# A change to a kernel

A Trainium2 kernel in raw Bass. Each change is traced through the code before it is run; then its result is given, and at the end why.

## The inputs

From the reference program:

~~~python
D_MODEL = 4096
BATCH = 1
SEQ = 256
DEPTH = 1
CHUNK = 64
PLE_DIM = 256
N_Q_HEADS = 32
N_KV_HEADS = 4
GROUP = N_Q_HEADS // N_KV_HEADS
HEAD_DIM = 64
D_ATTN = N_Q_HEADS * HEAD_DIM
D_KV = N_KV_HEADS * HEAD_DIM
WINDOW = 128
WINDOW_CHUNKS = WINDOW // CHUNK
D_CONV = D_MODEL // 2
CONV_WIDTH = 31
N_BRANCHES = 2
RMS_EPS = 1e-6
LN_EPS = 1e-5
D_IN = 3 * D_CONV + 2 * D_ATTN + 2 * D_KV
kernel_name = "hybrid_conformer_conv_swa_sink_block"
_drawn_inputs = setup_inputs
def setup_inputs(seed: int = 0) -> dict:
    key = jax.random.key(seed)
    ks = jax.random.split(key, 19)
    def nrm(k, shape, scale):
        return jax.random.normal(k, shape, jnp.float32) * scale
    return {
        "x": nrm(ks[0], (BATCH, SEQ, D_MODEL), 1.0),
        "p": nrm(ks[1], (DEPTH, BATCH, SEQ, PLE_DIM), 1.0),
        "w_in": nrm(ks[2], (DEPTH, D_MODEL, D_IN), D_MODEL ** -0.5),
        "b_in": nrm(ks[3], (DEPTH, D_IN), 0.02),
        "conv_w": nrm(ks[4], (DEPTH, CONV_WIDTH, D_CONV), CONV_WIDTH ** -0.5),
        "conv_b": nrm(ks[5], (DEPTH, D_CONV), 0.02),
        "conv_ln_g": 1.0 + nrm(ks[6], (DEPTH, D_CONV), 0.02),
        "conv_ln_b": nrm(ks[7], (DEPTH, D_CONV), 0.02),
        "attn_sinks": nrm(ks[8], (DEPTH, N_Q_HEADS), 1.0),
        "w_conv_out": nrm(ks[9], (DEPTH, D_CONV, D_MODEL), D_CONV ** -0.5),
        "w_attn_out": nrm(ks[10], (DEPTH, D_ATTN, D_MODEL), D_ATTN ** -0.5),
        "w_merge": nrm(ks[11], (DEPTH, D_MODEL, N_BRANCHES * D_MODEL), D_MODEL ** -0.5),
        "b_merge": nrm(ks[12], (DEPTH, N_BRANCHES * D_MODEL), 0.02),
        "w_out": nrm(ks[13], (DEPTH, D_MODEL, D_MODEL), D_MODEL ** -0.5),
        "pre_norm_g": 1.0 + nrm(ks[14], (DEPTH, D_MODEL), 0.02),
        "post_norm_g": 1.0 + nrm(ks[15], (DEPTH, D_MODEL), 0.02),
        "w_ple": nrm(ks[16], (DEPTH, PLE_DIM, D_MODEL), PLE_DIM ** -0.5),
        "w_ple_gate": nrm(ks[17], (DEPTH, D_MODEL, D_MODEL), D_MODEL ** -0.5),
        "ple_norm_g": 1.0 + nrm(ks[18], (DEPTH, D_MODEL), 0.02),
    }
def setup_inputs(seed=0):
    import zlib
    import numpy as np
    out = dict(_drawn_inputs(seed))
    spreads = {}
    factors = {'conv_ln_g': 15.259,
     'conv_ln_b': 15.903,
     'attn_sinks': 36.86,
     'b_merge': 8.0,
     'pre_norm_g': 2.871,
     'post_norm_g': 14.498,
     'ple_norm_g': 67.256,
     'b_in': 3.68,
     'conv_b': 6.01}
    for name, (base, spread) in spreads.items():
        noise = np.random.default_rng([zlib.crc32(name.encode()), seed]).standard_normal(out[name].shape)
        drawn = base * np.exp(spread * noise) if base else spread * noise
        out[name] = __import__('jax').numpy.asarray(drawn.astype(out[name].dtype))
    for name, factor in factors.items():
        out[name] = (out[name] * factor).astype(out[name].dtype)
    return out
~~~

## The kernel

This version passes the check below. Parts that the changes do not touch are left out, as marked.

~~~python
from contextlib import ExitStack
import numpy as np
import concourse.bass as bass
from concourse import mybir
F32 = mybir.dt.float32
F32R = mybir.dt.float32r
ALU = mybir.AluOpType
ACT = mybir.ActivationFunctionType
AX_X = mybir.AxisListType.X
P = 128
T = 256
D = 4096
DC = 2048
DKV = 256
PLE = 256
CHUNK = 64
NQ, NKV, HD = 32, 4, 64
TAPS = 31
RMS_EPS, LN_EPS = 1e-6, 1e-5
KT = D // P
KC = DC // P
CK = 4
GT = 2
# ... lines 24 to 29 stand in the diff
GD = D // GW
XB = 3
Y_EARLY = NC_
X1_FIRST = 2
UOFF = 2
CA0, CB0, CG0, Q0 = 0, DC, 2 * DC, 3 * DC
K0 = 4 * DC
AG0 = K0 + 2 * DKV
V_BIN, V_BM = 0, 84
V_PRE = V_BM + 64
# ... lines 40 to 42 left out
V_ALL = V_CW + 16 * TAPS
# ... lines 44 to 46 left out
CHUNK0, GROUP0 = {}, {}
_c = _g = 0
for _name, _groups, _chunks in STAGES:
    CHUNK0[_name], GROUP0[_name] = _c, _g
    _c, _g = _c + _chunks, _g + _groups
CHUNKS, GROUPS = _c, _g
# ... lines 53 to 56 left out
SUM_X = 1
# ... lines 58 to 62 left out
H0 = {"kv": 0, "q": 2, "ca": 2 + GA, "cb": 2 + 2 * GA, "ag": 2 + 3 * GA, "attn": 2 + 4 * GA, "cg": 2 + 4 * GA + GD,
      "conv": 2 + 5 * GA + GD}
Z0 = {"cb": 0, "ag": GA, "attn": 2 * GA, "cg": 2 * GA + GD, "conv": 3 * GA + GD, "gate": 3 * GA + 2 * GD}
def build(nc, xT, pT, vec, sinks, ident, ones, w_in, w_conv_out, w_attn_out, w_merge, w_out, w_ple, w_gate, outT):
    with ExitStack() as ctx:
# ... lines 68 to 75 left out
        feat = sb("feat", [P, KT, T], F32)
        vecs = sb("vecs", [P, V_ALL], F32)
        ones_sb = sb("ones_sb", [P, P], F32)
        t_lo = sb("t_lo", [P, GT, T], F32)
        s_buf = sb("s_buf", [P, GT, T], F32)
        g_buf = sb("g_buf", [P, GT, T], F32)
        sums = sb("sums", [P, GT, T], F32)
        rstd = sb("rstd", [P, T], F32)
        h_rstd = sb("h_rstd", [P, T], F32)
        with ExitStack() as u_ctx:
            x_blk = sb("x_blk", [P, XB, CK, T], F32, u_ctx)
            p_raw = sb("p_raw", [P, 2, T], F32, u_ctx)
            p_mov = sb("p_mov", [P, 2, 2, T], F32R, u_ctx)
        conv = sb("conv", [P, KC + UOFF, T], F32)
# ... lines 90 to 110 left out
        with ExitStack() as z_ctx:
            branch = sb("branch", [P, KC, 2, T], F32R, z_ctx)
# ... lines 113 to 120 left out
        ps_s = bank("ps_s", [P, 2 * T])
# ... lines 122 to 124 left out
        ones_landed, vec_landed, taps_landed, att_landed, kd_landed, p_landed = (
            sem(n) for n in ("ones_landed", "vec_landed", "taps_landed", "att_landed", "kd_landed", "p_landed"))
# ... lines 127 to 130 left out
        f_ready = sem("f_ready")
# ... lines 132 to 137 left out
        p_hi, p_ready = sem("p_hi"), sem("p_ready")
        u_done = sem("u_done")
        b_ready, b_hi, b_done = sem("b_ready"), sem("b_hi"), sem("b_done")
        y_done = sem("y_done")
        conv_init, conv_tap = sem("conv_init"), sem("conv_tap")
        ln_mean, ln_cent, ln_ready, ln_act = sem("ln_mean"), sem("ln_cent"), sem("ln_ready"), sem("ln_act")
        sum_in, sum_added, stat_done = sem("sum_in"), sem("sum_added"), sem("stat_done")
# ... lines 145 to 157 left out
        def _(sp):
# ... lines 159 to 199 left out
            sp.dma_start(p_raw[:], pT.rearrange("(k p) t -> p k t", p=P)).then_inc(p_landed, 16)
# ... lines 201 to 218 left out
        def _(pool):
            def clear(done):
                pool.wait_ge(stat_done, done)
                nc.gpsimd.memset(sums[:], 0.0).then_inc(sum_added, 1)
            def add(src, n):
                pool.wait_ge(sum_added, n)
                nc.gpsimd.tensor_tensor(sums[:], sums[:], src, ALU.add).then_inc(sum_added, 1)
            nc.gpsimd.memset(sums[:], 0.0).then_inc(sum_added, 1)
# ... lines 227 to 246 left out
            for i in range(ND):
# ... lines 248 to 250 left out
                nc.gpsimd.tensor_tensor(feat[:, r], feat[:, r], x_blk[:, i % XB], ALU.add).then_inc(x1_ready, 1)
# ... lines 252 to 254 left out
            for b in range(1, ND, 2):
                pool.wait_ge(o_step, b + 1)
                r = slice(CK * b, CK * b + CK)
                nc.gpsimd.tensor_tensor(e_ft[:, r], e_ft[:, r], feat[:, r], ALU.add).then_inc(o_ready[1], 1)
        @block.scalar
        def _(act):
            def split(c, dyn=0):
                act.wait_ge(w_landed[c % RING], dyn * 16 // RING + 16 * (c // RING + 1) if isinstance(dyn, int)
                            else dyn * (16 // RING) + 16 * (c // RING + 1))
# ... lines 264 to 277 stand in the diff
                    act.wait_ge(evacd, gdyn + g)
                nc.scalar.copy(t_lo[:], ps[:, 2 * (g % 2):2 * (g % 2) + 2, T:]).then_inc(lo_out, 1)
            def function(h, hdyn, dst, f, bias):
                act.wait_ge(scaled, hdyn + (h + 1))
                for a in range(GT):
                    last = nc.scalar.activation(dst[:, a], ps_z[:, a], f, bias=vecs[:, bass.ds(bias + a, 1)])
                last.then_inc(f_ready, 1)
            act.wait_ge(ones_landed, 16)
            nc.scalar.activation(rstd[:, 0:1], ones_sb[:, 0:1], ACT.Sqrt)
            def squares(b):
                act.wait_ge(x_landed[b], 16)
                for i in (2 * b, 2 * b + 1):
                    if i >= 2:
                        act.wait_ge(sum_added, SUM_X + i - 1)
                    nc.scalar.activation((s_buf, g_buf)[i % 2][:], x_in[:, 2 * i:2 * i + 2], ACT.Square).then_inc(sq_ready, 1)
            def xg_high(b):
                act.wait_ge(xg_ready, b + 1)
                nc.scalar.copy(mov[:, CK * b:CK * b + CK, 0], x_in[:, CK * b:CK * b + CK]).then_inc(xg_hi, 1)
            squares(0)
            split(0)
            xg_high(0)
            split(1)
# ... lines 300 to 321 stand in the diff
                        nk = P if c else CHUNK
                        if pos == ROW_MAX + STEP * c:
                            act.wait_ge(m_ready, n * NCH + (c + 1))
                            for u in range(4):
                                nc.scalar.activation(probs[:, u, 0:nk], score[u][:, 0:nk], ACT.Exp, bias=negm[:, u:u + 1],
                                                     scale=HD ** -0.5, accum_out=rowsum[:, u:u + 1])
                            nc.scalar.activation(esink[:], sdiff[:], ACT.Exp).then_inc(p_exp, 1)
                        if pos == TURNED + STEP * c:
                            act.wait_ge(t_done, n * NCH + (c + 1))
                            nc.scalar.copy(probs_t[0:nk], ps_t[0:nk]).then_inc(pt_ready, 1)
# ... lines 332 to 350 stand in the diff
                act.wait_ge(sum_added, i + SUM_MEAN)
                for a in range(2):
                    nc.scalar.activation(conv[:, bass.ds(i * 2 + a, 1)], conv[:, bass.ds(i * 2 + (a + UOFF), 1)], ACT.Identity,
                                         bias=vecs[:, bass.ds(i * 2 + (V_CB + a), 1)],
                                         scale=vecs[:, bass.ds(i * (2 * TAPS) + (V_CW + a * TAPS + TAPS - 1), 1)]
                                         ).then_inc(conv_init, 1)
                for jj in range(2):
                    c, g = CHUNK0["attn"] + jj * (ND + NC_), GROUP0["attn"] + 2 * jj
# ... lines 359 to 367 stand in the diff
                for a in range(GT):
# ... lines 369 to 377 stand in the diff
                    if i >= 2:
                        act.wait_ge(sum_added, SUM_LN + i - 1)
                    nc.scalar.activation((s_buf, g_buf)[i % 2][:], conv[:, 2 * i:2 * i + 2], ACT.Square).then_inc(sum_in, 1)
            def ln_root(pos):
# ... lines 382 to 384 left out
            splits(CHUNK0["cg"], hook=lambda i: (ln_squares(i), ln_root(i)))
# ... lines 386 to 388 left out
            with act.Fori(1, GA // 2) as n:
                for g in range(2):
                    splits(CHUNK0["cg"] + g * ND, n * (2 * ND))
                    conv_gate(n, g)
            def y_high(i):
                if i >= ND:
                    return
                act.wait_ge(y_done, GD + 2 * 2 * (i + 1))
                nc.scalar.copy(mov[:, CK * i:CK * i + CK, 0], feat[:, CK * i:CK * i + CK]).then_inc(y_hi, 1)
            def conv_out(j, late=None):
# ... lines 399 to 407 stand in the diff
            def out_group(g, j):
                half_out(GROUP0["out"] + g, j, CHUNK0["out"] + (g + 1) * ND, j * ND)
                act.wait_ge(evacd, j + (GROUP0["out"] + g + 1))
                act.wait_ge(sum_added, j + (SUM_OUT + g))
                nc.scalar.activation(s_buf[:], feat[:, bass.ds(j * GT + g * GT, GT)], ACT.Square).then_inc(sum_in, 1)
                act.wait_ge(sum_in, j + (KC // 2 + g + 1))
                for a in range(GT):
# ... lines 415 to 430 stand in the diff
                act.wait_ge(x1_ready, i + 1)
                nc.scalar.copy(mov[:, CK * i:CK * i + CK, 0], feat[:, CK * i:CK * i + CK]).then_inc(x1_hi, 1)
                if i + XB < ND:
                    act.dma_start(x_blk[:, i % XB], xT_v[:, CK * (i + XB):CK * (i + XB + 1)]).then_inc(xb_landed[i % XB], 16)
            for i in range(GD // 2):
                if i == X1_FIRST:
# ... lines 437 to 452 stand in the diff
                for a in range(GT):
# ... lines 454 to 460 stand in the diff
            with act.Fori(1, GD // 2 - 1) as n:
                for g in range(2):
                    splits(CHUNK0["gate"] + g * ND, n * (2 * ND))
                    gate_group(g, n * 2)
            for g in range(GD - 2, GD):
                splits(CHUNK0["gate"] + g * ND)
                gate_group(g, 0)
            act.wait_ge(norm_step, 3 * NORM_STEPS + 2)
            nc.scalar.activation(rstd[:], rstd[:], ACT.Sqrt).then_inc(root_ready, 1)
        @block.vector
        def _(dve):
            def split(c, dyn=0):
# ... lines 473 to 486 stand in the diff
                nc.vector.tensor_tensor(dst, ps[:, s:s + 2, 0:T], t_lo[:], ALU.add).then_inc(evacd, 1)
            def h_out(g, gdyn, dst):
                whole_out(g, gdyn, dst)
                dve.wait_ge(evacd, gdyn + (g + 1))
                nc.vector.tensor_tensor(dst, dst, over_tiles(GT, h_rstd), ALU.mult).then_inc(scaled, 1)
            def norm(k, n, eps, rstd=rstd):
                v, w = g_buf[:, 0], g_buf[:, 1]
                s = k * NORM_STEPS
                nc.vector.tensor_scalar(v, ps_s[:, 0:T], 1.0 / n, eps, ALU.mult, ALU.add).then_inc(norm_step, 1)
# ... lines 496 to 498 left out
                nc.vector.tensor_tensor(w, rstd[:], rstd[:], ALU.mult).then_inc(norm_step, 1)
                dve.wait_ge(norm_step, s + 3)
                nc.vector.scalar_tensor_tensor(out=w, in0=w, scalar=-0.5, in1=v, op0=ALU.mult, op1=ALU.mult).then_inc(norm_step, 1)
# ... lines 502 to 505 left out
            def low(dst, whole, high):
                return nc.vector.tensor_tensor(dst, whole, high.bitcast(F32), ALU.subtract)
            def over_tiles(k, rstd=rstd):
                return rstd[:].unsqueeze(1).to_broadcast([P, k, T])
            def gain(b):
                dve.wait_ge(sq_ready, 2 * b + 2)
                for t in range(CK * b, CK * b + CK):
                    last = nc.vector.tensor_scalar(x_in[:, t], x_in[:, t], vecs[:, V_PRE + t:V_PRE + t + 1], None, ALU.mult)
                last.then_inc(xg_ready, 1)
            dve.wait_ge(vec_landed, 16)
            gain(0)
            split(0)
# ... lines 518 to 528 stand in the diff
                    g = i - (2 * ND - 2)
                    h_out(g, 0, kv_t[:, GT * g:GT * g + GT])
                    dve.wait_ge(scaled, g + 1)
                    for a in range(GT * g, GT * g + GT):
# ... lines 533 to 543 stand in the diff
                nc.vector.tensor_copy(v_tok[:, 1:NCH, a * P:a * P + P], src[:, 1:NCH]).then_inc(vt_copied, 1)
            dve.wait_ge(att_landed, 32)
            nc.vector.tensor_scalar(nsink[:], sink[:], -1.0, None, ALU.mult).then_inc(vt_copied, 1)
# ... lines 547 to 549 left out
            dve.wait_ge(scaled, H0["ca"])
            with dve.Fori(0, NKV) as n:
# ... lines 552 to 556 left out
                nc.vector.tensor_copy(v_st[:, 1:NCH], v_tok[:, 1:NCH, bass.ds(n * HD, HD)]).then_inc(staged, 1)
                def head_out(c):
                    dve.wait_ge(pv_done, n * NCH + (c + 1))
                    nc.vector.tensor_scalar(feat[:, bass.ds(n * 4, 4), c * CHUNK:(c + 1) * CHUNK], ps_o[:, :, 0:CHUNK], 1.0, None,
                                            ALU.mult).then_inc(o_evacd, 1)
                def attention(pos):
                    for c in range(NCH):
                        nk = P if c else CHUNK
                        s, st = n * (4 * NCH), 4 * c
                        if pos == ROW_MAX + STEP * c:
                            dve.wait_ge(sc_done, n * NCH + (c + 1))
                            nc.vector.tensor_reduce(smax[:, 0:2], ps_sc[:, 0:2, 0:nk], AX_X, ALU.max)
                            nc.vector.tensor_reduce(smax[:, 2:4], ps_sc2[:, 0:2, 0:nk], AX_X, ALU.max).then_inc(att_step, 1)
                            dve.wait_ge(att_step, s + (st + 1))
                            nc.vector.scalar_tensor_tensor(out=negm[:], in0=smax[:], scalar=-(HD ** -0.5), in1=nsink[:, bass.ds(n, 1)],
                                                           op0=ALU.mult, op1=ALU.min).then_inc(att_step, 1)
                            dve.wait_ge(att_step, s + (st + 2))
                            nc.vector.tensor_tensor(sdiff[:], sink[:, bass.ds(n, 1)], negm[:], ALU.add).then_inc(m_ready, 1)
                        if pos == SCALED + STEP * c:
                            dve.wait_ge(p_exp, n * NCH + (c + 1))
                            nc.vector.tensor_tensor(denom[:], rowsum[:], esink[:], ALU.add).then_inc(att_step, 1)
# ... lines 578 to 580 left out
                            for u in range(4):
                                last = nc.vector.tensor_scalar(probs[:, u, 0:nk], probs[:, u, 0:nk], rden[:, u:u + 1], None, ALU.mult)
                            last.then_inc(p_norm, 1)
                        if pos == HEADS + STEP * c:
                            head_out(c)
                for g in range(2):
# ... lines 587 to 592 stand in the diff
            with dve.Fori(0, GA // 2) as n:
                for g in range(2):
# ... lines 595 to 616 stand in the diff
                    for at, j in taps:
                        if at != pos:
                            continue
                        lag = TAPS - 1 - j
                        for a in range(2):
# ... lines 622 to 625 left out
                            y = conv[:, bass.ds(i * 2 + a, 1), lag:T]
                            nc.vector.scalar_tensor_tensor(out=y, in0=conv[:, bass.ds(i * 2 + (a + UOFF), 1), 0:T - lag],
                                                           scalar=vecs[:, bass.ds(i * (2 * TAPS) + (V_CW + a * TAPS + j), 1)],
                                                           in1=y, op0=ALU.mult, op1=ALU.add).then_inc(conv_tap, 1)
                for jj in range(2):
                    base = jj * (ND + NC_)
                    c, g = CHUNK0["attn"] + base, GROUP0["attn"] + 2 * jj
# ... lines 633 to 652 stand in the diff
                    nc.vector.tensor_scalar(rstd[:], ps_s[:, 0:T], 1.0 / DC, None, ALU.mult).then_inc(ln_mean, 1)
                    dve.wait_ge(ln_mean, 1)
                for b in (2 * pos - 2, 2 * pos - 1) if 1 <= pos < 5 else ():
                    y = conv[:, 2 * b:2 * b + 2]
                    nc.vector.tensor_tensor(y, y, over_tiles(2), ALU.subtract).then_inc(ln_cent, 1)
                if pos == ND - 1:
                    dve.wait_ge(ln_cent, KC // 2)
                    dve.wait_ge(stat_done, 3)
# ... lines 661 to 669 left out
            def y_low(i):
# ... lines 671 to 673 left out
                r = slice(CK * i, CK * i + CK)
                low(mov[:, r, 1], feat[:, r], mov[:, r, 0]).then_inc(mov_ready, 1)
            def conv_out(j, late=None):
# ... lines 677 to 682 stand in the diff
                dve.wait_ge(evacd, gd + (g + 2))
                nc.vector.tensor_tensor(s_buf[:], s_buf[:], g_buf[:], ALU.mult).then_inc(y_done, 1)
# ... lines 685 to 703 stand in the diff
                    y = feat[:, CK * i:CK * i + CK]
                    nc.vector.tensor_tensor(y, y, over_tiles(CK), ALU.mult).then_inc(x1_part, 1)
            def x1_low(i):
                if 0 <= i < ND:
                    dve.wait_ge(x1_hi, i + 1)
                    r = slice(CK * i, CK * i + CK)
                    low(mov[:, r, 1], feat[:, r], mov[:, r, 0]).then_inc(mov_ready, 1)
            def x1(pos):
                if pos == X1_FIRST:
                    dve.wait_ge(stat_done, 4)
                    norm(2, D, RMS_EPS)
                    x1_scale(0)
                    x1_scale(1)
                elif pos > X1_FIRST:
                    x1_scale(pos - X1_FIRST + 1)
# ... lines 719 to 731 stand in the diff
            with dve.Fori(1, GD // 2 - 1) as n:
                for g in range(2):
                    splits(CHUNK0["gate"] + g * ND, n * (2 * ND))
                    gate_group(g, n * 2)
            for g in range(GD - 2, GD):
                splits(CHUNK0["gate"] + g * ND)
                gate_group(g, 0)
            dve.wait_ge(stat_done, 5)
            norm(3, D, RMS_EPS)
            dve.wait_ge(eg_ready, KT)
            for b in range(ND):
                r = slice(CK * b, CK * b + CK)
                nc.vector.tensor_tensor(e_ft[:, r], e_ft[:, r], over_tiles(CK), ALU.mult).then_inc(o_step, 1)
                if b % 2:
                    dve.wait_ge(o_step, b)
                    r = slice(CK * (b - 1), CK * b)
                    nc.vector.tensor_tensor(e_ft[:, r], e_ft[:, r], feat[:, r], ALU.add).then_inc(o_ready[0], 1)
        @block.tensor
        def _(pe):
            def products(c, dyn, g, operand, kt0, last_kt, i=0):
                slot, s = c % RING, 2 * (g % 2)
                for a in range(GT):
                    for k in range(CK):
# ... lines 755 to 757 left out
                        last = nc.tensor.matmul(ps[:, s + a, T:], w_lo[:, slot, k, a * P:a * P + P], operand[:, kt, 0],
                                                start=False, stop=(kt == last_kt), skip_group_check=True)
                last.then_inc(w_used, 1)
            def group(c, dyn, g, gdyn, operand, nk=ND, block_ready=None, hook=None):
                if g >= 2 or not isinstance(gdyn, int):
                    pe.wait_ge(evacd, gdyn + (g - 1))
                for i in range(nk):
                    pe.wait_ge(w_lo_ready, dyn + (c + i + 1))
                    if block_ready is not None:
                        pe.wait_ge(mov_ready, block_ready + i + 1)
# ... lines 768 to 785 stand in the diff
                for g in range(2):
                    group(CHUNK0[name] + g * ND, n * (2 * ND), GROUP0[name] + g, n * 2, mov,
                          hook=(lambda i: hook(g * ND + i)) if hook else None)
            with pe.Fori(0, GA // 2) as n:
# ... lines 790 to 792 left out
            for a, dst in enumerate((ps_t, ps_sc)):
                for c in range(NCH):
                    t0, nk = (c - 1) * CHUNK if c else 0, P if c else CHUNK
                    last = nc.tensor.transpose(dst[0:nk, c, :], kv_t[:, GT + a, t0:t0 + nk], ident_sb[:])
            last.then_inc(vt_done, 1)
            with pe.Fori(0, NKV) as n:
                def attention(pos):
                    for c in range(NCH):
                        t0, nk = (c - 1) * CHUNK if c else 0, P if c else CHUNK
                        if pos == TURN + STEP * c:
                            pe.wait_ge(p_norm, n * NCH + (c + 1))
                            for u in range(4):
                                last = nc.tensor.transpose(ps_t[:, u, :], probs[:, u, :], ident_sb[:])
                            last.then_inc(t_done, 1)
                        if pos == VALUES + STEP * c:
# ... lines 808 to 810 left out
                            for h in range(2):
                                last = nc.tensor.matmul(ps_o[HD * h:HD * h + HD, :, 0:CHUNK], v_st[0:nk, c, :],
                                                        probs_t[0:nk, 2 * h:2 * h + 2, :].rearrange("k a (b t) -> k (a b) t", t=CHUNK),
                                                        start=True, stop=True)
                            last.then_inc(pv_done, 1)
                    for c in range(NCH):
                        t0, nk = (c - 1) * CHUNK if c else 0, P if c else CHUNK
                        if pos == SCORES + STEP * c:
                            if c == 0:
                                pe.wait_ge(staged, n + 1)
                            for u in range(4):
                                h, pair = u // 2, u % 2
                                last = nc.tensor.matmul(score[u][:, 0:nk],
                                                        q_st[HD * h:HD * h + HD, c, 2 * pair:2 * pair + 2].rearrange("d a t -> d (a t)"),
                                                        k_st[HD * h:HD * h + HD, t0:t0 + nk], start=True, stop=True)
                            last.then_inc(sc_done, 1)
                stage("ca", n, attention)
            with pe.Fori(0, GA // 2) as n:
                stage("cb", n)
            with pe.Fori(0, GA // 2) as n:
                stage("ag", n)
            with pe.Fori(0, GD) as j:
                group(CHUNK0["attn"], j * (ND + NC_), GROUP0["attn"], j * 2, mov)
                pe.wait_ge(b_done, GA)
                group(CHUNK0["attn"] + ND, j * (ND + NC_), GROUP0["attn"] + 1, j * 2, branch, NC_)
# ... lines 836 to 845 stand in the diff
                stage("cg", n)
            with pe.Fori(0, GD) as j:
                group(CHUNK0["conv"], j * (ND + NC_), GROUP0["conv"], j * 2, mov)
                pe.wait_ge(b_done, 2 * GA)
                group(CHUNK0["conv"] + ND, j * (ND + NC_), GROUP0["conv"] + 1, j * 2, branch, NC_)
# ... lines 851 to 855 left out
            pe.wait_ge(p_ready, 1)
            for i in range(GD // 2):
                c = CHUNK0["ple"] + i
                pe.wait_ge(w_lo_ready, c + 1)
                for s in range(2):
                    if i == 0:
                        pe.wait_ge(evacd, GROUP0["ple"] + s - 1)
                    else:
                        pe.wait_ge(ple_out, 2 * i + s - 1)
                    for a in range(GT):
                        for k in range(2):
# ... lines 867 to 869 left out
                            nc.tensor.matmul(acc, hi, p_mov[:, k, 0], start=(k == 0), stop=False)
                            nc.tensor.matmul(acc, hi, p_mov[:, k, 1], start=False, stop=False)
                            last = nc.tensor.matmul(acc, lo, p_mov[:, k, 0], start=False, stop=(k == 1))
# ... lines 873 to 879 stand in the diff
            group(CHUNK0["gate"] + ND, 0, GROUP0["gate"] + 1, 0, mov)
            with pe.Fori(1, GD // 2) as n:
# ... lines 882 to 888 stand in the diff
    def lay(name, shape=None):
        a = np.asarray(inputs[name])[0]
        return np.ascontiguousarray(a if shape is None else a.reshape(shape))
# ... lines 892 to 913 left out
~~~

## The check

Each version is built for the chip and then run in the instruction-level simulator with its race detector on. The run must end, and the outputs must be finite and agree with the reference within bounds. A version can fail by a data race, a semaphore race, a deadlock, NaN or inf, wrong values, a read of memory that it has not written, or a refusal by the build. The simulator fills memory that was never written with NaN and refuses most reads of bytes that still belong to an earlier tile.

## Change 1, to the kernel above

~~~diff
--- before.py
+++ after.py
@@ -24,6 +24,7 @@
 GW = GT * P
 RING = 4
 AHEAD = RING - 1
+TAKEN = 2
 ND = KT // CK
 NC_ = KC // CK
 GA = DC // GW
@@ -264,14 +265,22 @@
                 if c >= RING or not isinstance(dyn, int):
                     act.wait_ge(w_used, dyn + (c - RING + 1))
                 nc.scalar.copy(w_hi[:, c % RING], w_raw[:, c % RING]).then_inc(w_hi_ready, 1)
-            def splits(c, dyn=0, nk=ND, hook=None, stop=CHUNKS, first=None):
+            def split_at(c, dyn=0):
+                if c + AHEAD < CHUNKS:
+                    split(c + AHEAD, dyn)
+            def splits(c, dyn=0, nk=ND, hook=None, first=None, taken=TAKEN):
                 for i in range(nk):
                     if first:
                         first(i)
-                    if c + i + AHEAD < stop:
-                        split(c + i + AHEAD, dyn)
+                    if i >= taken:
+                        split_at(c + i, dyn)
                     if hook:
                         hook(i)
+            def between(end, dyn, *steps):
+                for i in range(TAKEN):
+                    split_at(end + i, dyn)
+                    if i < len(steps):
+                        steps[i]()
             def half_out(g, gdyn, c_end, cdyn):
                 act.wait_ge(w_used, cdyn + c_end)
                 if g > 0 or not isinstance(gdyn, int):
@@ -300,22 +309,24 @@
             squares(1)
             split(2)
             xg_high(1)
-            def squares_ahead(i):
-                if i % 2 and (i + AHEAD) // 2 < ND:
-                    squares((i + AHEAD) // 2)
+            def kv_first(i):
+                if i % 2 and i // 2 + 2 < ND:
+                    xg_high(i // 2 + 2)
             def kv_hook(i):
-                if i % 2 and (i + AHEAD) // 2 < ND:
-                    xg_high((i + AHEAD) // 2)
-                if i == 2 * ND - 2:
+                if i % 2 == 0 and i // 2 + 2 < ND:
+                    squares(i // 2 + 2)
+                if i == 2 * ND - 3:
                     act.wait_ge(norm_step, 2)
                     nc.scalar.activation(h_rstd[:], h_rstd[:], ACT.Sqrt).then_inc(root_ready, 1)
                 if i >= 2 * ND - 2:
                     half_out(i - (2 * ND - 2), 0, i + 1, 0)
-            splits(0, nk=2 * ND, hook=kv_hook, first=squares_ahead)
+            splits(0, nk=2 * ND, hook=kv_hook, first=kv_first, taken=0)
+            between(2 * ND, 0)
             with act.Fori(0, GA // 2) as n:
                 for g in range(2):
                     splits(CHUNK0["q"] + g * ND, n * (2 * ND))
                     half_out(GROUP0["q"] + g, n * 2, CHUNK0["q"] + (g + 1) * ND, n * (2 * ND))
+                    between(CHUNK0["q"] + (g + 1) * ND, n * (2 * ND))
             with act.Fori(0, NKV) as n:
                 def attention(pos):
                     for c in range(NCH):
@@ -332,19 +343,23 @@
                 for g in range(2):
                     splits(CHUNK0["ca"] + g * ND, n * (2 * ND), hook=lambda i: attention(g * ND + i))
                     half_out(GROUP0["ca"] + g, n * 2, CHUNK0["ca"] + (g + 1) * ND, n * (2 * ND))
+                    between(CHUNK0["ca"] + (g + 1) * ND, n * (2 * ND))
             with act.Fori(0, GA // 2) as n:
                 for g in range(2):
                     splits(CHUNK0["cb"] + g * ND, n * (2 * ND))
                     half_out(GROUP0["cb"] + g, n * 2, CHUNK0["cb"] + (g + 1) * ND, n * (2 * ND))
-                    function(H0["cb"] + g, n * 2, s_buf, ACT.Sigmoid, n * (2 * GT) + (V_BIN + CB0 // P + g * GT))
+                    between(CHUNK0["cb"] + (g + 1) * ND, n * (2 * ND), lambda: function(
+                        H0["cb"] + g, n * 2, s_buf, ACT.Sigmoid, n * (2 * GT) + (V_BIN + CB0 // P + g * GT)))
             with act.Fori(0, GA // 2) as n:
                 for g in range(2):
                     splits(CHUNK0["ag"] + g * ND, n * (2 * ND))
                     half_out(GROUP0["ag"] + g, n * 2, CHUNK0["ag"] + (g + 1) * ND, n * (2 * ND))
-                    function(H0["ag"] + g, n * 2, s_buf, ACT.Silu, n * (2 * GT) + (V_BIN + AG0 // P + g * GT))
-                    act.wait_ge(b_ready, n * 2 + (g + 1))
-                    nc.scalar.copy(branch[:, bass.ds(n * (2 * GT) + g * GT, GT), 0], feat[:, bass.ds(n * (2 * GT) + g * GT, GT)]
-                                   ).then_inc(b_hi, 1)
+                    tile = n * (2 * GT) + g * GT
+                    def gated_high():
+                        act.wait_ge(b_ready, n * 2 + (g + 1))
+                        nc.scalar.copy(branch[:, bass.ds(tile, GT), 0], feat[:, bass.ds(tile, GT)]).then_inc(b_hi, 1)
+                    between(CHUNK0["ag"] + (g + 1) * ND, n * (2 * ND),
+                            lambda: function(H0["ag"] + g, n * 2, s_buf, ACT.Silu, tile + (V_BIN + AG0 // P)), gated_high)
             with act.Fori(0, GD // 2) as i:
                 act.wait_ge(u_done, GA)
                 act.wait_ge(taps_landed, 16)
@@ -359,9 +374,11 @@
                     cd, gd = i * (2 * (ND + NC_)), i * 4
                     splits(c, cd)
                     half_out(g, gd, c + ND, cd)
-                    function(H0["attn"] + jj, i * 2, g_buf, ACT.Sigmoid, i * (2 * GT) + (V_BM + KT + jj * GT))
+                    between(c + ND, cd, lambda: function(
+                        H0["attn"] + jj, i * 2, g_buf, ACT.Sigmoid, i * (2 * GT) + (V_BM + KT + jj * GT)))
                     splits(c + ND, cd, NC_)
                     half_out(g + 1, gd, c + ND + NC_, cd)
+                    between(c + ND + NC_, cd)
             def conv_gate(n, g):
                 tile = n * (2 * GT) + g * GT
                 act.wait_ge(ln_ready, n * 2 + (g + 1))
@@ -369,9 +386,11 @@
                     nc.scalar.activation(g_buf[:, a], s_buf[:, a], ACT.Silu, bias=vecs[:, bass.ds(tile + (V_LB + a), 1)],
                                          scale=vecs[:, bass.ds(tile + (V_LG + a), 1)]).then_inc(ln_act, 1)
                 half_out(GROUP0["cg"] + g, n * 2, CHUNK0["cg"] + (g + 1) * ND, n * (2 * ND))
-                function(H0["cg"] + g, n * 2, s_buf, ACT.Silu, tile + (V_BIN + CG0 // P))
-                act.wait_ge(b_ready, n * 2 + (GA + g + 1))
-                nc.scalar.copy(branch[:, bass.ds(tile, GT), 0], g_buf[:]).then_inc(b_hi, 1)
+                def gated_high():
+                    act.wait_ge(b_ready, n * 2 + (GA + g + 1))
+                    nc.scalar.copy(branch[:, bass.ds(tile, GT), 0], g_buf[:]).then_inc(b_hi, 1)
+                between(CHUNK0["cg"] + (g + 1) * ND, n * (2 * ND),
+                        lambda: function(H0["cg"] + g, n * 2, s_buf, ACT.Silu, tile + (V_BIN + CG0 // P)), gated_high)
             def ln_squares(pos):
                 for i in (2 * pos - 4, 2 * pos - 3) if 2 <= pos < 6 else ():
                     act.wait_ge(ln_cent, i + 1)
@@ -399,9 +418,10 @@
                 c, g = CHUNK0["conv"], GROUP0["conv"]
                 splits(c, j * (ND + NC_))
                 half_out(g, j * 2, c + ND, j * (ND + NC_))
-                function(H0["conv"], j, g_buf, ACT.Sigmoid, j * GT + V_BM)
+                between(c + ND, j * (ND + NC_), lambda: function(H0["conv"], j, g_buf, ACT.Sigmoid, j * GT + V_BM))
                 splits(c + ND, j * (ND + NC_), NC_, hook=late)
                 half_out(g + 1, j * 2, c + ND + NC_, j * (ND + NC_))
+                between(c + ND + NC_, j * (ND + NC_))
             with act.Fori(0, GD - 1) as j:
                 conv_out(j)
             conv_out(GD - 1, y_high)
@@ -415,16 +435,17 @@
                     y = feat[:, bass.ds(j * GT + (g * GT + a), 1)]
                     nc.scalar.activation(y, y, ACT.Identity, scale=vecs[:, bass.ds(j * GT + (V_POST + g * GT + a), 1)]
                                          ).then_inc(yg_ready, 1)
+                between(CHUNK0["out"] + (g + 1) * ND, j * ND)
             splits(CHUNK0["out"], first=lambda i: y_high(i + Y_EARLY))
             out_group(0, 0)
             splits(CHUNK0["out"] + ND)
             out_group(1, 0)
+            act.wait_ge(p_landed, 16)
+            nc.scalar.copy(p_mov[:, :, 0], p_raw[:]).then_inc(p_hi, 1)
             with act.Fori(1, GD // 2) as n:
                 for g in range(2):
                     splits(CHUNK0["out"] + g * ND, n * (2 * ND))
                     out_group(g, n * 2)
-            act.wait_ge(p_landed, 16)
-            nc.scalar.copy(p_mov[:, :, 0], p_raw[:]).then_inc(p_hi, 1)
             def x1_high(i):
                 if not 0 <= i < ND:
                     return
@@ -437,16 +458,19 @@
                     act.wait_ge(norm_step, 2 * NORM_STEPS + 2)
                     nc.scalar.activation(rstd[:], rstd[:], ACT.Sqrt).then_inc(root_ready, 1)
                 x1_high(i - X1_FIRST - 1)
-                split(CHUNK0["ple"] + i + AHEAD)
+                if i >= TAKEN:
+                    split_at(CHUNK0["ple"] + i)
                 act.wait_ge(ple_half, i + 1)
                 nc.scalar.copy(e_ft[:, CK * i:CK * i + GT], ps[:, 0:2, 0:T]).then_inc(ple_out, 1)
                 act.wait_ge(w_used, CHUNK0["ple"] + i + 1)
                 nc.scalar.copy(e_ft[:, CK * i + GT:CK * i + CK], ps[:, 2:4, 0:T]).then_inc(ple_out, 1)
             def gate_group(g, j):
                 half_out(GROUP0["gate"] + g, j, CHUNK0["gate"] + (g + 1) * ND, j * ND)
+                split_at(CHUNK0["gate"] + (g + 1) * ND, j * ND)
                 act.wait_ge(sum_added, j + (SUM_E + g))
                 act.wait_ge(evacd, j + (GROUP0["gate"] + g + 1))
                 nc.scalar.activation(s_buf[:], ps_z[:], ACT.Sigmoid).then_inc(f_ready, 1)
+                split_at(CHUNK0["gate"] + (g + 1) * ND + 1, j * ND)
                 act.wait_ge(e_ready, j + (g + 1))
                 nc.scalar.activation(s_buf[:], e_ft[:, bass.ds(j * GT + g * GT, GT)], ACT.Square).then_inc(sum_in, 1)
                 act.wait_ge(sum_in, j + (KC // 2 + GD + g + 1))
@@ -454,7 +478,7 @@
                     e = e_ft[:, bass.ds(j * GT + (g * GT + a), 1)]
                     nc.scalar.activation(e, e, ACT.Identity, scale=vecs[:, bass.ds(j * GT + (V_PLEG + g * GT + a), 1)]
                                          ).then_inc(eg_ready, 1)
-            splits(CHUNK0["gate"], first=lambda i: x1_high(GD // 2 + i - X1_FIRST - 1))
+            splits(CHUNK0["gate"], first=lambda i: x1_high(GD // 2 + i - X1_FIRST - 1), taken=0)
             gate_group(0, 0)
             splits(CHUNK0["gate"] + ND)
             gate_group(1, 0)
@@ -473,14 +497,22 @@
                 dve.wait_ge(w_hi_ready, dyn + (c + 1))
                 nc.vector.tensor_tensor(w_lo[:, c % RING], w_raw[:, c % RING], w_hi[:, c % RING].bitcast(F32),
                                         ALU.subtract).then_inc(w_lo_ready, 1)
-            def splits(c, dyn=0, nk=ND, hook=None, stop=CHUNKS, first=None):
+            def split_at(c, dyn=0):
+                if c + AHEAD < CHUNKS:
+                    split(c + AHEAD, dyn)
+            def splits(c, dyn=0, nk=ND, hook=None, first=None, taken=TAKEN):
                 for i in range(nk):
                     if first:
                         first(i)
-                    if c + i + AHEAD < stop:
-                        split(c + i + AHEAD, dyn)
+                    if i >= taken:
+                        split_at(c + i, dyn)
                     if hook:
                         hook(i)
+            def between(end, dyn, *steps):
+                for i in range(TAKEN):
+                    split_at(end + i, dyn)
+                    if i < len(steps):
+                        steps[i]()
             def whole_out(g, gdyn, dst):
                 dve.wait_ge(lo_out, gdyn + (g + 1))
                 s = 2 * (g % 2)
@@ -518,11 +550,10 @@
             split(1)
             gain(1)
             split(2)
-            def gain_ahead(i):
-                if i % 2 and (i + AHEAD) // 2 < ND:
-                    gain((i + AHEAD) // 2)
             def kv_hook(i):
-                if i == 2 * ND - 2:
+                if i % 2 == 0 and i // 2 + 2 < ND:
+                    gain(i // 2 + 2)
+                if i == 2 * ND - 3:
                     dve.wait_ge(stat_done, 1)
                     norm(0, D, RMS_EPS, h_rstd)
                 if i >= 2 * ND - 2:
@@ -533,11 +564,13 @@
                         bias = V_BIN + K0 // P + a
                         last = nc.vector.tensor_scalar(kv_t[:, a], kv_t[:, a], vecs[:, bias:bias + 1], None, ALU.add)
                     last.then_inc(kv_ready, 1)
-            splits(0, nk=2 * ND, hook=kv_hook, first=gain_ahead)
+            splits(0, nk=2 * ND, hook=kv_hook, taken=0)
+            between(2 * ND, 0)
             with dve.Fori(0, GA // 2) as n:
                 for g in range(2):
                     splits(CHUNK0["q"] + g * ND, n * (2 * ND))
                     h_out(GROUP0["q"] + g, n * 2, feat[:, bass.ds(n * (2 * GT) + g * GT, GT)])
+                    between(CHUNK0["q"] + (g + 1) * ND, n * (2 * ND))
             dve.wait_ge(vt_done, 1)
             for a, src in enumerate((ps_t, ps_sc)):
                 nc.vector.tensor_copy(v_tok[0:CHUNK, 0, a * P:a * P + P], src[0:CHUNK, 0])
@@ -587,6 +620,7 @@
                     splits(CHUNK0["ca"] + g * ND, n * (2 * ND), hook=lambda i: attention(g * ND + i))
                     tile = n * (2 * GT) + g * GT
                     h_out(GROUP0["ca"] + g, n * 2, conv[:, bass.ds(tile + UOFF, GT)])
+                    between(CHUNK0["ca"] + (g + 1) * ND, n * (2 * ND))
                 head_out(NCH - 1)
                 dve.wait_ge(o_evacd, n * NCH + (NCH + 1))
             dve.wait_ge(scaled, H0["cb"])
@@ -595,22 +629,28 @@
                     splits(CHUNK0["cb"] + g * ND, n * (2 * ND))
                     tile = n * (2 * GT) + g * GT
                     h_out(GROUP0["cb"] + g, n * 2, ps_z[:])
-                    dve.wait_ge(f_ready, n * 2 + (Z0["cb"] + g + 1))
-                    for a in range(GT):
-                        u = conv[:, bass.ds(tile + (UOFF + a), 1)]
-                        last = nc.vector.scalar_tensor_tensor(out=u, in0=u, scalar=vecs[:, bass.ds(tile + (V_BIN + CA0 // P + a), 1)],
-                                                              in1=s_buf[:, a:a + 1], op0=ALU.add, op1=ALU.mult)
-                    last.then_inc(u_done, 1)
+                    def gate_a():
+                        dve.wait_ge(f_ready, n * 2 + (Z0["cb"] + g + 1))
+                        for a in range(GT):
+                            u = conv[:, bass.ds(tile + (UOFF + a), 1)]
+                            last = nc.vector.scalar_tensor_tensor(
+                                out=u, in0=u, scalar=vecs[:, bass.ds(tile + (V_BIN + CA0 // P + a), 1)],
+                                in1=s_buf[:, a:a + 1], op0=ALU.add, op1=ALU.mult)
+                        last.then_inc(u_done, 1)
+                    between(CHUNK0["cb"] + (g + 1) * ND, n * (2 * ND), gate_a)
             with dve.Fori(0, GA // 2) as n:
                 for g in range(2):
                     splits(CHUNK0["ag"] + g * ND, n * (2 * ND))
                     tile = n * (2 * GT) + g * GT
                     h_out(GROUP0["ag"] + g, n * 2, ps_z[:])
-                    dve.wait_ge(f_ready, n * 2 + (Z0["ag"] + g + 1))
                     o = feat[:, bass.ds(tile, GT)]
-                    nc.vector.tensor_tensor(o, o, s_buf[:], ALU.mult).then_inc(b_ready, 1)
-                    dve.wait_ge(b_hi, n * 2 + (g + 1))
-                    low(branch[:, bass.ds(tile, GT), 1], o, branch[:, bass.ds(tile, GT), 0]).then_inc(b_done, 1)
+                    def gate_o():
+                        dve.wait_ge(f_ready, n * 2 + (Z0["ag"] + g + 1))
+                        nc.vector.tensor_tensor(o, o, s_buf[:], ALU.mult).then_inc(b_ready, 1)
+                    def gated_low():
+                        dve.wait_ge(b_hi, n * 2 + (g + 1))
+                        low(branch[:, bass.ds(tile, GT), 1], o, branch[:, bass.ds(tile, GT), 0]).then_inc(b_done, 1)
+                    between(CHUNK0["ag"] + (g + 1) * ND, n * (2 * ND), gate_o, gated_low)
             with dve.Fori(0, GD // 2) as i:
                 taps = [(1 + j * (2 * (ND + NC_) - 1) // (TAPS - 1), j) for j in range(TAPS - 1)]
                 def conv_taps(pos):
@@ -633,20 +673,25 @@
                     cd, gd = i * (2 * (ND + NC_)), i * 4
                     splits(c, cd, hook=lambda k: conv_taps(base + k))
                     h_out(g, gd, ps_z[:])
+                    between(c + ND, cd)
                     splits(c + ND, cd, NC_, hook=lambda k: conv_taps(base + ND + k))
                     whole_out(g + 1, gd, s_buf[:])
                     dve.wait_ge(f_ready, i * 2 + (Z0["attn"] + jj + 1))
                     dve.wait_ge(evacd, gd + (g + 2))
                     nc.vector.tensor_tensor(feat[:, bass.ds(i * (2 * GT) + jj * GT, GT)], s_buf[:], g_buf[:], ALU.mult).then_inc(y_done, 1)
+                    between(c + ND + NC_, cd)
             def conv_gate(n, g):
                 tile = n * (2 * GT) + g * GT
                 nc.vector.tensor_tensor(s_buf[:], conv[:, bass.ds(tile, GT)], over_tiles(GT), ALU.mult).then_inc(ln_ready, 1)
                 h_out(GROUP0["cg"] + g, n * 2, ps_z[:])
-                dve.wait_ge(ln_act, n * 4 + (2 * g + 2))
-                dve.wait_ge(f_ready, n * 2 + (Z0["cg"] + g + 1))
-                nc.vector.tensor_tensor(g_buf[:], g_buf[:], s_buf[:], ALU.mult).then_inc(b_ready, 1)
-                dve.wait_ge(b_hi, n * 2 + (GA + g + 1))
-                low(branch[:, bass.ds(tile, GT), 1], g_buf[:], branch[:, bass.ds(tile, GT), 0]).then_inc(b_done, 1)
+                def gate_conv():
+                    dve.wait_ge(ln_act, n * 4 + (2 * g + 2))
+                    dve.wait_ge(f_ready, n * 2 + (Z0["cg"] + g + 1))
+                    nc.vector.tensor_tensor(g_buf[:], g_buf[:], s_buf[:], ALU.mult).then_inc(b_ready, 1)
+                def gated_low():
+                    dve.wait_ge(b_hi, n * 2 + (GA + g + 1))
+                    low(branch[:, bass.ds(tile, GT), 1], g_buf[:], branch[:, bass.ds(tile, GT), 0]).then_inc(b_done, 1)
+                between(CHUNK0["cg"] + (g + 1) * ND, n * (2 * ND), gate_conv, gated_low)
             def centre(pos):
                 if pos == 1:
                     dve.wait_ge(stat_done, 2)
@@ -677,6 +722,7 @@
                 c, g, gd = CHUNK0["conv"], GROUP0["conv"], j * 2
                 splits(c, j * (ND + NC_))
                 h_out(g, gd, ps_z[:])
+                between(c + ND, j * (ND + NC_))
                 splits(c + ND, j * (ND + NC_), NC_, hook=late)
                 whole_out(g + 1, gd, s_buf[:])
                 dve.wait_ge(f_ready, j + (Z0["conv"] + 1))
@@ -685,19 +731,23 @@
                 dve.wait_ge(y_done, j * 2 + (GD + 1))
                 y = feat[:, bass.ds(j * GT, GT)]
                 nc.vector.tensor_tensor(y, y, s_buf[:], ALU.add).then_inc(y_done, 1)
+                between(c + ND + NC_, j * (ND + NC_))
             with dve.Fori(0, GD - 1) as j:
                 conv_out(j)
             conv_out(GD - 1, y_low)
             splits(CHUNK0["out"], first=lambda i: y_low(i + Y_EARLY))
             whole_out(GROUP0["out"], 0, feat[:, 0:GT])
+            between(CHUNK0["out"] + ND, 0)
             splits(CHUNK0["out"] + ND)
             whole_out(GROUP0["out"] + 1, 0, feat[:, GT:2 * GT])
+            between(CHUNK0["out"] + 2 * ND, 0)
+            dve.wait_ge(p_hi, 1)
+            low(p_mov[:, :, 1], p_raw[:], p_mov[:, :, 0]).then_inc(p_ready, 1)
             with dve.Fori(1, GD // 2) as n:
                 for g in range(2):
                     splits(CHUNK0["out"] + g * ND, n * (2 * ND))
                     whole_out(GROUP0["out"] + g, n * 2, feat[:, bass.ds(n * (2 * GT) + g * GT, GT)])
-            dve.wait_ge(p_hi, 1)
-            low(p_mov[:, :, 1], p_raw[:], p_mov[:, :, 0]).then_inc(p_ready, 1)
+                    between(CHUNK0["out"] + (g + 1) * ND, n * (2 * ND))
             def x1_scale(i):
                 if 0 <= i < ND:
                     dve.wait_ge(yg_ready, CK * (i + 1))
@@ -719,13 +769,16 @@
                     x1_low(pos - X1_FIRST - 1)
             for i in range(GD // 2):
                 x1(i)
-                split(CHUNK0["ple"] + i + AHEAD)
+                if i >= TAKEN:
+                    split_at(CHUNK0["ple"] + i)
             def gate_group(g, j):
                 whole_out(GROUP0["gate"] + g, j, ps_z[:])
+                split_at(CHUNK0["gate"] + (g + 1) * ND, j * ND)
                 dve.wait_ge(f_ready, j + (Z0["gate"] + g + 1))
                 e = e_ft[:, bass.ds(j * GT + g * GT, GT)]
                 nc.vector.tensor_tensor(e, e, s_buf[:], ALU.mult).then_inc(e_ready, 1)
-            splits(CHUNK0["gate"], first=lambda i: x1(GD // 2 + i))
+                split_at(CHUNK0["gate"] + (g + 1) * ND + 1, j * ND)
+            splits(CHUNK0["gate"], first=lambda i: x1(GD // 2 + i), taken=0)
             gate_group(0, 0)
             splits(CHUNK0["gate"] + ND)
             gate_group(1, 0)
@@ -768,18 +821,18 @@
                     products(c + i, dyn, g, operand, CK * i, CK * nk - 1)
                     if hook:
                         hook(i)
-            def total(src, n_src, out):
+            def total(src, out):
                 for a in range(GT):
-                    last = nc.tensor.matmul(out, ones_sb[:], src[:, a], start=(n_src == 0 and a == 0), stop=(a == 1),
+                    last = nc.tensor.matmul(out, ones_sb[:], src[:, a], start=(a == 0), stop=(a == 1),
                                             skip_group_check=True)
                 return last
             for b in range(ND):
-                if b == ND - 1:
-                    pe.wait_ge(ones_landed, 16)
-                    pe.wait_ge(sum_added, SUM_X + KT // 2)
-                    total(sums, 0, ps_s[:, 0:T]).then_inc(stat_done, 1)
                 pe.wait_ge(mov_ready, b + 1)
                 for g in range(2):
+                    if b == ND - 2 and g == 1:
+                        pe.wait_ge(ones_landed, 16)
+                        pe.wait_ge(sum_added, SUM_X + KT // 2)
+                        total(sums, ps_s[:, 0:T]).then_inc(stat_done, 1)
                     pe.wait_ge(w_lo_ready, 2 * b + g + 1)
                     products(2 * b + g, 0, g, mov, CK * b, KT - 1)
             def stage(name, n, hook=None):
@@ -836,10 +889,10 @@
             def layer_norm(i):
                 if i == 1:
                     pe.wait_ge(sum_added, SUM_MEAN + KC // 2)
-                    total(sums, 0, ps_s[:, 0:T]).then_inc(stat_done, 1)
+                    total(sums, ps_s[:, 0:T]).then_inc(stat_done, 1)
                 if i == ND - 2:
                     pe.wait_ge(sum_added, SUM_LN + KC // 2)
-                    total(sums, 0, ps_s[:, 0:T]).then_inc(stat_done, 1)
+                    total(sums, ps_s[:, 0:T]).then_inc(stat_done, 1)
             group(CHUNK0["cg"], 0, GROUP0["cg"], 0, mov, hook=layer_norm)
             group(CHUNK0["cg"] + ND, 0, GROUP0["cg"] + 1, 0, mov)
             with pe.Fori(1, GA // 2) as n:
@@ -873,7 +926,7 @@
                     last.then_inc(w_used if s else ple_half, 1)
                 if i == X1_FIRST - 1:
                     pe.wait_ge(sum_added, SUM_OUT + GD)
-                    total(sums, 0, ps_s[:, 0:T]).then_inc(stat_done, 1)
+                    total(sums, ps_s[:, 0:T]).then_inc(stat_done, 1)
             pe.wait_ge(ple_out, GD - 1)
             group(CHUNK0["gate"], 0, GROUP0["gate"], 0, mov, block_ready=2 * ND)
             pe.wait_ge(ple_out, GD)
@@ -882,7 +935,7 @@
                 for g in range(2):
                     group(CHUNK0["gate"] + g * ND, n * (2 * ND), GROUP0["gate"] + g, n * 2, mov)
             pe.wait_ge(sum_added, SUM_E + GD)
-            total(sums, 0, ps_s[:, 0:T]).then_inc(stat_done, 1)
+            total(sums, ps_s[:, 0:T]).then_inc(stat_done, 1)
 def kernel(**inputs):
     import concourse.bacc as bacc
     from concourse.bass_utils import run_bass_kernel_spmd
~~~

### Trace

1. Hunks in the diff's order.
 - `TAKEN = 2` is new.
 - ACT gets `split_at`, a `splits` that skips its first `taken` trips, and `between(end, dyn, *steps)`. These touch w_raw, w_hi, `w_used` and `w_hi_ready`.
 - ACT kv: squares and xg_high change places, and the Sqrt moves to i == 2*ND-3.
 - ACT q to conv: `between` follows each half_out; function and gated_high become steps.
 - ACT out: `between` is added and the p_mov high copy moves before the Fori. Ple splits only for i >= 2. gate_group takes two split_at calls; the first gate splits has taken=0.
 - DVE mirrors all of this, with gain in kv_hook, norm(0) at 13, and the p_mov low part moved.
 - PE: `total` loses `n_src`; the first total moves to b == ND-2, g == 1.

2. Constants: KT=32, CK=4, so ND=8, NC_=4, GD=16, GA=8, RING=4, AHEAD=3. `split(c)` on ACT waits `w_used >= c-3`, so split_at(c) waits for chunks up to c-1.

3. Is every chunk split exactly once and in order?
 - kv: 0, 1, 2 by hand; taken=0 gives 3..18 for i=0..15; between(16) gives 19, 20.
 - q starts at 16: i=2..7 gives 21..26, and between(24) gives 27, 28. The next group's i=2 is split(29).
 - attn: a group of 8, `between(c + ND, cd)`, then NC_=4 with i=2,3, then `between(c + ND + NC_, cd)`: contiguous.
 - Ple: the last out `between` ends at ple and gives ple+3, ple+4; i=2..7 gives ple+5..ple+10, which is gate+2. Gate with taken=0 gives gate+3..gate+10; gate_group(0,0) gives +11, +12; the next i=2 gives +13.
 - The last group has end = CHUNKS, so `if c + AHEAD < CHUNKS` drops both. g=14 has end CHUNKS-8, which is legal.
 - DVE has the same calls. In out it calls `between` itself, where ACT has it inside out_group; the counts match. Dynamic offsets are 12 or 16 per trip, multiples of RING, so `c % RING` is right.

4. kv, first trips. ACT i=0: split(3), squares(2). DVE i=0: split(3), gain(2), which waits `sq_ready` 6, met by squares(2). ACT i=1: xg_high(2) waits `xg_ready` 3, met by gain(2). A middle trip, i=6: squares(5) and gain(5). Last: squares(7) at i=10, xg_high(7) at i=11. Each block b has squares, gain, xg_high in the same relative order as before, so the unprinted Pool code meets the same sequence.

5. Can the moved total stall? PE waits `SUM_X + KT // 2` = 17 before chunk 13, having run chunks 0..12. squares(7) follows ACT split(13), which needs w_used 10: reached. The Sqrt at i=13 follows split(16), which needs w_used 13, chunks 0..12: reached before the total. DVE norm waits `stat_done` 1, which follows without chunk 13. No cycle. norm writes g_buf, whose last square was added before the total could start. The total opens with start=(a == 0) in ps_s, a bank apart from the kv accumulators, so their written-bits are untouched.

6. `n_src` was 0 in all printed calls, and every printed call now has two arguments. The start flag is unchanged.

7. Does `between` deadlock? Its second split waits `w_used >= end+1`, so PE must run the next group's first chunk. That chunk needs w_lo of `end`, split earlier, and `evacd` of the group two before (`gdyn + (g - 1)`), already evacuated. At kv/q, group 2 needs evacd 1, given at i=14. ag: ACT runs split, function (waits scaled from h_out), split, gated_high (waits b_ready). DVE runs h_out, split, gate_o (waits f_ready), split, gated_low (waits b_hi). Each wait points to an earlier step of the other engine. attn's branch group waits `b_done` GA only after its own eight mov chunks, so it does not hold chunk `end` either.

8. Buffers around the delayed steps. function(g+1) writes s_buf only after scaled of h_out(g+1), which follows gate_o of g on DVE. h_out(g+1) rewrites ps_z only after DVE passed f_ready for g. In cg, `ln_ready` of the next group follows gated_low, so g_buf is not overwritten early. Closures run at once, so `g` and `tile` are current. The added splits touch only SBUF weight rings, guarded by w_used and w_hi_ready.

9. Attention. Positions 8 and 9 now follow both between splits, so they need chunk 8 used, which comes after PE hook(7). A PE hook(7) waiting on ACT or DVE position 8 or later would deadlock. The position constants are left out; the dataflow has p_norm made before TURN and pt_ready before VALUES, which gives no such backward wait. At the end of ca, head_out(NCH-1) follows `between`. PE needs only hook(15) and then chunk 0; the last VALUES makes that head's data rather than consuming its evacuation.

10. Layer norm. centre(1) waits stat_done 2 from PE hook(1); chunks up to cg+4 are already split. split(cg+5) waits w_used cg+2, incremented before that hook. Hook(6) needs squares from ACT positions 2..5, whose last split needs w_used cg+5. No cycle.

11. conv_out's last trip: y_high(0) writes mov after half_out has waited `c + ND`, so PE is done with the mov group. Out chunk 0 needs block 0, converted in the late hook, so the second `between` split is met. y_high(7) at i=3 needs y_done 16+32, which DVE reaches before out.

12. p_mov moved. Its region overlaps conv: 12288+2048+4096 = 18432 bytes, and conv is 18*1024 = 18432. conv's last read, in conv_gate, precedes ln_ready, which ACT waited on long before out. So the early write is safe. The move is needed: the last out `between` waits for ple chunk 0, which waits `p_ready`; now p_hi and p_ready come earlier. Does p_landed arrive by then? If SP issued p_raw behind the later out weights, this would hang; SP's order around that DMA is left out.

13. Ple trip 0: s=0 and s=1 wait evacd only, both met, so w_used ple+1 needs nothing later from ACT. Trip 1 waits ple_out 1 and 2, from ACT i=0. The total at i=1 feeds norm(2) at position 2, and split(ple+5) follows without a cycle.

14. gate_group: the second ACT split needs the next group's first chunk, which needs evacd two groups back. For gate group 2 that is whole_out(0), done. DVE raises e_ready before its own second split, and ACT waits it after its own. s_buf is rewritten by Square only after e_ready.

15. Weighing: no printed line gives a fault. The riskiest new access is the early p_mov copy, closed by `act.wait_ge(p_landed, 16)` and the finished conv reads. The remaining doubt is a deadlock through SP's unprinted order or the attention constants. The forecast is a pass.

Verdict before the run: it passes the check (chance of passing: 80 in 100).

### Result

The version passed the check.

## Why change 1 passed

A near version deadlocked:

~~~text
DeadlockException: Deadlock detected!
simulate(): machine quiescent with 8 timeline(s) still parked — deadlock:
  Core 0: DVE waits for ACT, ACT waits for PE, PE waits for DVE.
  The program has branches, so an instruction said to be still to come may never run.
  Core 0: DVE is stuck at I-6001 (TensorTensor, kernel.py:498): w_hi_ready (Sem121) is 852 and must be >= 853. ACT I-2946 (TensorCopy, kernel.py:267) adds 1 on each pass of its loop, and ACT is stuck in that loop at I-3129; 66 more instructions would add to it.
[cut]
~~~

From that version to this one:

~~~diff
--- before.py
+++ after.py
@@ -441,10 +441,10 @@
             splits(CHUNK0["out"] + ND)
             out_group(1, 0)
+            act.wait_ge(p_landed, 16)
+            nc.scalar.copy(p_mov[:, :, 0], p_raw[:]).then_inc(p_hi, 1)
             with act.Fori(1, GD // 2) as n:
                 for g in range(2):
                     splits(CHUNK0["out"] + g * ND, n * (2 * ND))
                     out_group(g, n * 2)
-            act.wait_ge(p_landed, 16)
-            nc.scalar.copy(p_mov[:, :, 0], p_raw[:]).then_inc(p_hi, 1)
             def x1_high(i):
                 if not 0 <= i < ND:
@@ -742,4 +742,6 @@
             whole_out(GROUP0["out"] + 1, 0, feat[:, GT:2 * GT])
             between(CHUNK0["out"] + 2 * ND, 0)
+            dve.wait_ge(p_hi, 1)
+            low(p_mov[:, :, 1], p_raw[:], p_mov[:, :, 0]).then_inc(p_ready, 1)
             with dve.Fori(1, GD // 2) as n:
                 for g in range(2):
@@ -747,6 +749,4 @@
                     whole_out(GROUP0["out"] + g, n * 2, feat[:, bass.ds(n * (2 * GT) + g * GT, GT)])
                     between(CHUNK0["out"] + (g + 1) * ND, n * (2 * ND))
-            dve.wait_ge(p_hi, 1)
-            low(p_mov[:, :, 1], p_raw[:], p_mov[:, :, 0]).then_inc(p_ready, 1)
             def x1_scale(i):
                 if 0 <= i < ND:
~~~

The near version broke at the end of the out groups. The code decides it. The stages hold 16, 64, 64, 64, 64, 192, 64, 192 and 128 chunks before ple, so `CHUNK0["ple"]` is 848. The last out `between` has end 848, so its second step splits chunk 852. On ACT that waits `w_used` at 849, which counts ple chunk 0. PE runs that chunk only after `pe.wait_ge(p_ready, 1)`.

In this version DVE issues `low(p_mov[:, :, 1], ...).then_inc(p_ready, 1)`, and ACT its copy with `p_hi`, before the out `Fori`, so nothing behind that split is needed.

The near version has both behind the loop. Its message agrees: DVE is stuck with `w_hi_ready` at 852 needing 853, which is the split of chunk 852. ACT, stuck in its loop at I-3129, likely at `w_used`, waits for PE. PE, likely at `p_ready`, waits for DVE. The only differing lines are those two blocks.

The kernel before the change had the late order too. There the last out split was chunk 850, needing `w_used` 847, which counts chunks 0 to 846 and so no ple chunk, and the order was harmless.

The early write is safe because the conv bytes beneath `p_mov` were last read in the cg stage, and `act.wait_ge(p_landed, 16)` covers the raw data.

On a chip. No chip run of this version is shown, and a pass in the simulator leaves that open.

The trace in hindsight. The forecast was right, and step 12 decided it: it names `p_ready` as needed by "the last out `between`", which is exactly the near version's cycle.

Step 3 is false in "Dynamic offsets are 12 or 16 per trip": attn on ACT and DVE uses `i * (2 * (ND + NC_))`, which is 24. It is still a multiple of RING, so the slots hold.

Step 7's remark on `b_done` covers the ag `between`. For `between(c + ND, cd)` the branch chunk is the one waited for, and the eighth ag `gated_low` has already been issued by then.

Steps 9 and 12 rested on left-out lines: the attention positions, and SP's place for the `p_raw` load. The pass settles both doubts for the simulator only.

To carry over. When splits are moved ahead across a stage boundary, compute for the last one which chunk its `w_used` wait counts, and check that everything PE needs for that chunk is issued earlier on the waiting engines.
